# A change to a kernel

A Trainium2 kernel in raw Bass. Each change is traced through the code before it is run; then its result is given, and at the end why.

## The inputs

From the reference program:

~~~python
D_MODEL = 1024
BATCH = 1
SEQ = 512
DEPTH = 1
HEAD_DIM = 64
ROPE_THETA = 10000.0
NORM_EPS = 1e-6
NEG_INF = -1e30
DIFF_HEADS = 4
DIFF_V_DIM = 2 * HEAD_DIM
DIFF_WIDTH = DIFF_HEADS * DIFF_V_DIM
Q_BLOCK = 128
NSA_HEADS = 8
NSA_KV_GROUPS = 2
NSA_HEADS_PER_GROUP = NSA_HEADS // NSA_KV_GROUPS
NSA_WIDTH = NSA_HEADS * HEAD_DIM
KV_COLS = NSA_KV_GROUPS * HEAD_DIM
CMP_BLOCK = 32
CMP_STRIDE = 16
CMP_HIDDEN = 4 * HEAD_DIM
SLC_BLOCK = 64
SLC_TOPK = 16
WINDOW = 512
NSA_Q_BLOCK = 64
N_BRANCHES = 3
MIX_WIDTH = DIFF_WIDTH + NSA_WIDTH
IN_COLS = 2 * DIFF_HEADS * 2 * HEAD_DIM + DIFF_WIDTH + NSA_WIDTH + 6 * KV_COLS + NSA_HEADS * N_BRANCHES
D_FF = ((8 * D_MODEL + 3 * 256 - 1) // (3 * 256)) * 256
DEPTH_2 = 2
N_EVEN = (DEPTH_2 + 1) // 2
N_ODD = DEPTH_2 // 2
D_CONV_A = D_MODEL // 2
N_FOX_HEADS = (D_MODEL // 2) // HEAD_DIM
D_FOX = N_FOX_HEADS * HEAD_DIM
SHORT_CONV_WIDTH = 3
CONFORMER_CONV_WIDTH = 31
BLOCK_Q = 128
_FF_RAW = -(-8 * D_MODEL // 3)
OFF_GB = 0
def setup_inputs(seed=0):
    out = dict(first_inputs(seed))
    for name, value in second_inputs(seed + 1).items():
        if name != "x":
            out[name + "_2"] = value
    return out
def setup_inputs(seed=0):
    import zlib
    import numpy as np
    out = dict(_drawn_inputs(seed))
    spreads = {}
    factors = {'lambda_q2': 8.0,
     'k_cmp_pos': 8.0,
     'b_pw1_2': 5.798,
     'b_dw_2': 3.237,
     'ln_b_2': 6.635,
     'b_pw2_2': 3.814}
    for name, (base, spread) in spreads.items():
        noise = np.random.default_rng([zlib.crc32(name.encode()), seed]).standard_normal(out[name].shape)
        drawn = base * np.exp(spread * noise) if base else spread * noise
        out[name] = jnp.asarray(drawn.astype(out[name].dtype))
    for name, factor in factors.items():
        out[name] = (out[name] * factor).astype(out[name].dtype)
    return out
~~~

## The kernel

This version passes the check below. Parts that the changes do not touch are left out, as marked.

~~~python
import math
from contextlib import ExitStack, contextmanager
import numpy as np
import concourse.bass as bass
from concourse import mybir
P = 128
S = 512
D = 1024
KC = D // P
NB = S // P
HD = 64
F = 2816
FC = F // P
CMP_STRIDE, CMP_LEN = 16, 32
NCMP = (S - CMP_LEN) // CMP_STRIDE + 1
# ... lines 16 to 19 left out
UNIT, DOWN_UNIT = 8, FC // 2
SLOTS, RAW = 4, 4
A_STREAM = ["kc", "vc", "vg0", "vg1", "vg2", "nq0", "nq1", "nq2", "ck0", "cv0", "nq3", "ks", "ck1", "cv1", "kw", "dq0", "ck2", "cv2",
            "dq1", "dq2", "ck3", "cv3", "dq3", "dk0", "w2", "dk1", "dk2", "dk3", "dv0", "dv1", "dv2", "dv3"]
A_CHUNK = {**{f"{w}{c}": 4 * j + c for j, w in enumerate(("dq", "dk", "dv", "nq")) for c in range(4)},
# ... lines 25 to 33 left out
CMP = 32
WOVEN = [f"{w}{c}" for c in range(1, 4) for w in ("gc", "xa", "gb")]
B_ORDER = ["f", "gc0", "xa0", "gb0", "v0", "v1", "v2", "v3"] + [f"{w}{c}" for c in range(4) for w in "qk"] + WOVEN
B_CHUNK = {**{f"{w}{c}": 4 * j + c for j, w in enumerate(("gb", "gc", "xa", "q", "k", "v")) for c in range(4)}, "f": 24}
# ... lines 38 to 47 left out
SEGMENTS = [(UNIT, A_UNITS + KC + 2 * FC), (DOWN_UNIT, 2 * KC),
            (UNIT, len(B_ORDER) + KC + 2 * FC), (DOWN_UNIT, 2 * KC),
            (UNIT, len(CONFORMER) + KC + 2 * FC), (DOWN_UNIT, 2 * KC)]
# ... lines 51 to 74 left out
class Count:
    def __init__(self):
        self.base, self.reg, self.per = {}, None, {}
    def now(self, name, more=0):
        value = self.base.get(name, 0) + more
        return self.reg * self.per[name] + value if self.reg is not None and name in self.per else value
    def take(self, name, n=1):
        self.base[name] = self.base.get(name, 0) + n
        return self.now(name)
# ... lines 84 to 112 left out
FOX_ROUNDS = [r for c in (0, 2) for r in ([(c, 3)], [(c, 0), (c, 2)], [(c + 1, 3)], [(c + 1, 0), (c + 1, 2)], [(c, 1), (c + 1, 1)])]
# ... lines 114 to 126 left out
def of_half(k):
    return slice((k // KC) * H, (k // KC + 1) * H)
def two_blocks(nc, xt, cols_in, tabs_in, angles_in, w8, w11, decay_rows, out):
    ctx = ExitStack()
    with ctx:
        def sb(name, shape, dt=F32, where=None):
            return (where or ctx).enter_context(nc.sbuf_tensor(name, shape, dt))
        def sem(name):
            return ctx.enter_context(nc.semaphore(name))
# ... lines 136 to 139 left out
        raw = sb("raw", [P, RAW, DOWN_UNIT * P])
        w_hi = sb("w_hi", [P, SLOTS, DOWN_UNIT * P], F32R)
        w_lo = sb("w_lo", [P, SLOTS, DOWN_UNIT * P], F32R)
# ... lines 143 to 201 left out
        y_conv = sb("y_conv", [P, 4, S], F32, region)
        padded = sb("padded", [P, S + 2], F32, region)
        read = ExitStack()
        decay = sb("decay", [P, 8, S], F32, read)
        read.close()
        fox_parts = sb("fox_parts", [P, 4, 2, S], F32R, region)
        fox_hi, fox_lo = fox_parts[:, :, 0, :], fox_parts[:, :, 1, :]
        e_fox = sb("e_fox", [P, 2, 4, S], F32, region)
        t_fox = sb("t_fox", [P, 2, 2, S], F32, region)
        neg_max_b = sb("neg_max_b", [P, 32], F32, region)
        row_sum_b = sb("row_sum_b", [P, 32], F32, region)
        inv_sum_b = sb("inv_sum_b", [P, 32], F32, region)
        region.close()
        region = ExitStack()
        forget = sb("forget", [8, 5, S], F32, region)
        region.close()
        region = ExitStack()
        glu = sb("glu", [P, KC, S + TAPS - 1], F32, region)
        y_dw = sb("y_dw", [P, KC, S], F32, region)
        op_hi = sb("op_hi", [P, len(CONV_PE), 2, OP], F32R, region)
        op_lo = sb("op_lo", [P, len(CONV_PE), 2, OP], F32R, region)
        glu_lo = sb("glu_lo", [P, 2, S], F32R, region)
        square_sum = sb("square_sum", [P, S], F32, region)
        ln_mean = sb("ln_mean", [P, NB], F32, region)
        ln_less = sb("ln_less", [P, NB], F32, region)
        region.close()
        psum = ctx.enter_context(nc.psum_tensor("psum", [P, 8, 512], F32))
        STAT_ROW, STAT_COL = 6, 7
        ident = tabs[:, TAB["ident"]:TAB["ident"] + P]
        weights_landed = [sem(f"weights_landed_{j}") for j in range(RAW)]
        x_landed = [sem(f"x_landed_{j}") for j in range(4)]
        cols_landed, tabs_landed, decay_stored, decay_landed, stored = (
            sem(s) for s in ("cols_landed", "tabs_landed", "decay_stored", "decay_landed", "stored"))
        unit_taken, high_split, units_split, first_high, first_half = (
            sem(s) for s in ("unit_taken", "high_split", "units_split", "first_high", "first_half"))
        x_ready, x_final, half_done = sem("x_ready"), sem("x_final"), sem("half_done")
        unit_done, column_added, row_spread, pivot_added, ln_columns, mean_spread = (
            sem(s) for s in ("unit_done", "column_added", "row_spread", "pivot_added", "ln_columns", "mean_spread"))
        lam_summed, hid_turned, cmp_scored, cmp_transposed = (
            sem(s) for s in ("lam_summed", "hid_turned", "cmp_scored", "cmp_transposed"))
        pair_scored, pair_transposed, pair_mixed = (
            sem(s) for s in ("pair_scored", "pair_transposed", "pair_mixed"))
        pair_maxed, coef_ready, pair_copied_dve, head_done = (
            sem(s) for s in ("pair_maxed", "coef_ready", "pair_copied_dve", "head_done"))
        later_set = sem("later_set")
        pair_exped, pair_copied_act, second_weighed, weighed, combined = (
            sem(s) for s in ("pair_exped", "pair_copied_act", "second_weighed", "weighed", "combined"))
        fox_scored, fox_transposed, fox_mixed, o_turned = (sem(s) for s in ("fox_scored", "fox_transposed", "fox_mixed", "o_turned"))
        fox_maxed, fox_coef, fox_copied_dve = (sem(s) for s in ("fox_maxed", "fox_coef", "fox_copied_dve"))
        fox_exped, fox_copied_act, fox_weighed, fox_values = (
            sem(s) for s in ("fox_exped", "fox_copied_act", "fox_weighed", "fox_values"))
        sum_added, squares_added = sem("sum_added"), sem("squares_added")
        evacuated, summed, col_scaled, col_ready, row_ready = (
            sem(s) for s in ("evacuated", "summed", "col_scaled", "col_ready", "row_ready"))
        post_scaled, h_low = sem("post_scaled"), sem("h_low")
        rope_parted_cos = sem("rope_parted_cos")
        set_up, rope_parted, rope_added, angles_scaled = (sem(s) for s in ("set_up", "rope_parted", "rope_added", "angles_scaled"))
        tok_turned, tok_placed, tok_low, vc_read, w2_read, pads_set = (
            sem(s) for s in ("tok_turned", "tok_placed", "tok_low", "vc_read", "w2_read", "pads_set"))
        conv_chunk, glu_low, chunk_joined = sem("conv_chunk"), sem("glu_low"), sem("chunk_joined")
        mean_ready, ln_step, mean_taken = sem("mean_ready"), sem("ln_step"), sem("mean_taken")
        hid_low, cmp_step, cmp_weighed = (sem(s) for s in ("hid_low", "cmp_step", "cmp_weighed"))
        coef_step, diff_step = sem("coef_step"), sem("diff_step")
        hidden, hidden_low, mix_step, forget_step, glu_ready, tapped, centred, normed = (
            sem(s) for s in ("hidden", "hidden_low", "mix_step", "forget_step", "glu_ready", "tapped", "centred", "normed"))
        glu_high, op_placed, conv_moved, ln_squared = (sem(s) for s in ("glu_high", "op_placed", "conv_moved", "ln_squared"))
        h_high, squared, rooted, lam_exped, gates_ready = (
            sem(s) for s in ("h_high", "squared", "rooted", "lam_exped", "gates_ready"))
        hid_read = sem("hid_read")
        rope_shifted, tok_high, v_out, hid_silu, hid_high, cmp_exped, cmp_turned = (
            sem(s) for s in ("rope_shifted", "tok_high", "v_out", "hid_silu", "hid_high", "cmp_exped", "cmp_turned"))
        diff_squared, diff_rooted = sem("diff_squared"), sem("diff_rooted")
        silu_ready, hidden_high, forget_act, sigmoid_ready, ln_silu = (
            sem(s) for s in ("silu_ready", "hidden_high", "forget_act", "sigmoid_ready", "ln_silu"))
# ... lines 276 to 283 left out
        def block_tokens(kind, j, halves):
            a, first = divmod(j, 8)
            return tok_parts[:, kind, a, 8 * a + first:8 * a + first + 8 * (64 * halves - 1) + 1:8]
        def pair_query(step, m):
            kind, n, b, i = step
            half, t = slice(HD * m, HD * m + HD), slice(i * P, (i + 1) * P)
            return dqk[half, n, t] if kind == "diff" else nqk[half, n, t]
        def pair_keys(step, m):
            kind, n, b, i = step
            half, t = slice(HD * m, HD * m + HD), slice(0, (i + 1) * P)
# ... lines 294 to 296 left out
        def _(sp):
            sp.dma_start(cols[:], cols_in).then_inc(cols_landed, 16)
            n = Count()
            at = {UNIT: 0, DOWN_UNIT: 0}
            def load(tiles, source, i, j):
                slot = j % RAW
                if n.base.get("units_split", 0) + 1 > RAW:
                    sp.wait_ge(units_split, n.now("units_split", 1 - RAW))
                n.take("units_split")
                sp.dma_start(raw[:, slot, 0:tiles * P], source[i]).then_inc(weights_landed[slot], 16)
            for tiles, count in SEGMENTS:
                source = w8 if tiles == UNIT else w11
                peel = SLOTS if n.base.get("units_split", 0) == 0 else 0
# ... lines 310 to 315 left out
                    sp.dma_start(angles, angles_in).then_inc(tabs_landed, 16)
                times, rest = divmod(count - peel, SLOTS)
                phase = n.base.get("units_split", 0)
                first = at[tiles] + peel
                with n.loop(sp, times, units_split=SLOTS) as i:
                    for j in range(SLOTS):
                        load(tiles, source, i * SLOTS + (first + j), phase + j)
                for j in range(rest):
                    load(tiles, source, first + times * SLOTS + j, phase + j)
                at[tiles] += count
            for k in range(2 * KC):
                if k in FINAL_BY_DVE:
                    sp.wait_ge(x_final, FINAL_BY_DVE.index(k) + 1)
                else:
                    sp.wait_ge(x_ready, 5 * 2 * KC + sum(j not in FINAL_BY_DVE for j in range(k + 1)))
                sp.dma_start(out[:, k % KC, of_half(k)], x[:, k % KC, of_half(k)]).then_inc(stored, 16)
            sp.wait_ge(stored, 16 * 2 * KC)
        @block.gpsimd
        def _(pool):
            n = Count()
            def split(tiles, j):
                slot, w = j % SLOTS, tiles * P
                pool.wait_ge(weights_landed[j % RAW], n.take(f"landed_{j % RAW}", 16))
                if n.base.get("units", 0) >= SLOTS:
                    pool.wait_ge(unit_done, n.now("units", 1 - SLOTS))
                pool.sem_inc(unit_taken, 1)
                nc.gpsimd.tensor_scalar(w_hi[:, slot, 0:w], raw[:, j % RAW, 0:w], 1.0, 1.0, ALU.mult, ALU.mult)\
                    .then_inc(high_split, 1)
                pool.wait_ge(high_split, n.take("units"))
                nc.gpsimd.tensor_tensor(w_lo[:, slot, 0:w], raw[:, j % RAW, 0:w], w_hi[:, slot, 0:w].bitcast(F32),
# ... lines 346 to 358 stand in the diff
                    if k in by_dve:
                        continue
                    pool.wait_ge(post_scaled, n.now("post_scaled"))
                    part = x[:, k % KC, of_half(k)]
                    nc.gpsimd.tensor_tensor(part, part, tmp_half(k), ALU.add).then_inc(x_ready, 1)
            def add_chunk(k):
                c = LN_ORDER[k]
                pool.wait_ge(centred, k + 1)
                nc.gpsimd.tensor_tensor(total[:], (y_dw[:, LN_ORDER[0], :] if k == 1 else total[:]), y_dw[:, c, :], ALU.add)\
                    .then_inc(sum_added, 1)
                pool.wait_ge(ln_squared, k + 1)
                nc.gpsimd.tensor_tensor(square_sum[:], square_sum[:], squares[:, k % 2, :], ALU.add).then_inc(squares_added, 1)
            def weigh_pairs():
                for t, (kind, head, b, i) in enumerate(STEPS):
                    c, w = step_col(t), (i + 1) * P
                    if combined_by_dve(t):
                        continue
                    pool.wait_ge(coef_ready, t + 1)
                    if kind == "diff":
                        nc.gpsimd.tensor_scalar(e_ring[:, 1, t % 4, 0:w], e_ring[:, 1, t % 4, 0:w], coef[:, c:c + 1],
                                                None, ALU.mult).then_inc(second_weighed, 1)
                        pool.wait_ge(second_weighed, n.take("second_weighed"))
                        nc.gpsimd.tensor_tensor(e_ring[:, 0, t % 4, 0:w], e_ring[:, 0, t % 4, 0:w], e_ring[:, 1, t % 4, 0:w],
                                                ALU.add).then_inc(weighed, 1)
                    else:
                        nc.gpsimd.tensor_tensor(e_ring[:, :, t % 4, 0:w], e_ring[:, :, t % 4, 0:w],
                                                coef[:, c:c + 2].unsqueeze(2).to_broadcast([P, 2, w]), ALU.mult).then_inc(weighed, 1)
            def weigh_fox(rounds):
                for r in rounds:
                    if r >= len(FOX_ROUNDS):
                        continue
                    steps = FOX_ROUNDS[r]
                    pool.wait_ge(fox_coef, r + 1)
                    for k, (step, off) in enumerate(zip(steps, places(steps))):
                        part, c, w = slice(off, off + (step[1] + 1) * P), 2 * (steps_upto(FOX_ROUNDS, r) + k), (step[1] + 1) * P
                        ins = nc.gpsimd.tensor_tensor(e_fox[:, :, r % 4, part], e_fox[:, :, r % 4, part],
                                                      inv_sum_b[:, c:c + 2].unsqueeze(2).to_broadcast([P, 2, w]), ALU.mult)
                    ins.then_inc(fox_weighed, 1)
            ends, u = [], 0
            for tiles, count in SEGMENTS:
                cuts = [(at + TOGETHER, add_norm) for at in NORMS_AT[:-1] if u < at + TOGETHER <= u + count]
                if u == 0:
                    cuts.insert(0, (A_UNITS + SLOTS, weigh_pairs))
                if u == NORMS_AT[1]:
                    first = u + len(B_ORDER) - len(WOVEN) + SLOTS
                    cuts[1:1] = [(first + j, lambda rounds=rounds: weigh_fox(rounds)) for j, rounds in enumerate(WOVEN_ROUNDS)]
                if u == CONFORMER_AT:
                    at_norm = cuts.pop(0)
                    sums = [(u + at, lambda k=k: add_chunk(k)) for k, at in SUM_AFTER.items()]
                    cuts = [at_norm] + sums + cuts
                for at, action in cuts:
                    ends.append((tiles, at, action))
                if (cuts or [(None, None)])[-1][0] != u + count:
                    ends.append((tiles, u + count, None))
                u += count
            for tiles, end, action in ends:
                count = end - n.base.get("units", 0)
                peel = SLOTS if n.base.get("units", 0) == 0 else 0
# ... lines 417 to 423 stand in the diff
                per = {f"landed_{j}": 16 * SLOTS // RAW for j in range(RAW)}
                if times:
                    with n.loop(pool, times, units=SLOTS, **per):
                        for j in range(SLOTS):
                            split(tiles, phase + j)
                for j in range(rest):
                    split(tiles, phase + j)
                if action:
                    action()
            add_norm(FINAL_BY_DVE)
        @block.tensor
        def _(pe):
            n = Count()
            def three(out_ap, lhs, rhs, first, last):
                pe.matmul(out_ap, lhs[0], rhs[0], start=first, stop=False)
                pe.matmul(out_ap, lhs[0], rhs[1], start=False, stop=False)
                return pe.matmul(out_ap, lhs[1], rhs[0], start=False, stop=last)
            def next_unit():
                slot = n.base.get("units_split", 0) % SLOTS
                pe.wait_ge(units_split, n.take("units_split"))
                return [lambda t, w=w: w[:, slot, t * P:(t + 1) * P] for w in (w_hi, w_lo)]
            def next_bank():
                g = n.base.get("group", 0)
                if g >= 4:
                    pe.wait_ge(evacuated, n.now("group", -3))
                n.take("group")
                return g % 4
            def feature_unit(h, tiles=UNIT, first=True, last=True, bank=None, width=S, k_wait=None):
                w = next_unit()
                for t in range(tiles):
                    if k_wait is not None:
# ... lines 455 to 484 left out
            def last_unit(h, tiles, banks, first):
                w = next_unit()
                for t in range(tiles):
                    mm = three(psum[:, banks[0], 0:H], [w[0](t), w[1](t)], [part[:, 0:H] for part in h(t)], first and t == 0, t == tiles - 1)
# ... lines 489 to 493 left out
                for t in range(tiles):
                    mm = three(psum[:, banks[1], H:S], [w[0](t), w[1](t)], [part[:, H:S] for part in h(t)], first and t == 0, t == tiles - 1)
# ... lines 496 to 498 left out
            def opening(order, h):
                banks, units = [], []
                for u in range(OPEN):
                    banks.append(next_bank())
                    if u < OPEN - 1:
                        units.append(next_unit())
                start = n.base.get("h_low", 0)
                n.take("h_low", KC)
                def part(u, t):
                    c = order[t]
                    return three(psum[:, banks[u], :], [units[u][0](c), units[u][1](c)], h(c), t == 0, t == KC - 1)
                for t in range(KC - 2):
                    pe.wait_ge(h_low, start + t + 1)
                    for u in range(OPEN - 1):
                        part(u, t)
                    if t == OPENED_LATE:
                        units.append(next_unit())
                    for k in range(t + 1 if t == OPENED_LATE else 0):
                        part(OPEN - 1, k)
                    if t > OPENED_LATE:
                        part(OPEN - 1, t)
                pe.wait_ge(h_low, start + KC)
                for u in range(OPEN):
                    part(u, KC - 2)
                    part(u, KC - 1).then_inc(unit_done, 1)
            def opening_by_halves():
                banks, units = [], []
                for u in range(TOGETHER):
                    banks.append(next_bank())
                    units.append(next_unit())
                start = n.base["h_low"]
                n.take("h_low", 2 * KC)
                for k in range(2 * KC):
                    t = k % KC
                    pe.wait_ge(h_low, start + k + 1)
                    for u in range(TOGETHER):
                        mm = three(psum[:, banks[u], of_half(k)], [units[u][0](t), units[u][1](t)], [h_hi[:, t, of_half(k)], h_lo[:, t, of_half(k)]],
# ... lines 536 to 550 left out
            def w_out(order=tuple(range(KC)), h=h_of):
# ... lines 552 to 555 left out
                last_unit(h, UNIT, banks, True)
            def swiglu():
                opening_by_halves()
                times = (2 * FC - OPEN) // 4
                with n.loop(pe, times, units_split=4, group=4):
# ... lines 561 to 564 left out
                def hidden_of(part):
                    return lambda t: [g_hi[:, part * DOWN_UNIT + t, :], g_lo[:, part * DOWN_UNIT + t, :]]
                for c in range(KC - 1):
                    bank = next_bank()
                    for part in range(2):
                        if c == 0:
                            pe.wait_ge(hidden_low, start + (part + 1) * DOWN_UNIT)
                        feature_unit(hidden_of(part), DOWN_UNIT, part == 0, part == 1, bank)
                banks = [next_bank(), next_bank()]
                w = next_unit()
                for t in range(DOWN_UNIT):
                    for j in range(2):
                        mm = three(psum[:, banks[j], j * H:(j + 1) * H], [w[0](t), w[1](t)], [part[:, j * H:(j + 1) * H] for part in hidden_of(0)(t)],
# ... lines 578 to 583 left out
            def pair_attention(warm, extra):
                pe.wait_ge(rope_added, len(ROPES))
                for t in range(len(STEPS) + PAIR_MIX):
                    if t < len(STEPS):
# ... lines 588 to 590 left out
                        elif t == 1:
# ... lines 592 to 660 left out
            def fox_scores(r, first):
# ... lines 662 to 667 left out
                for k, (step, off) in enumerate(zip(steps, places(steps))):
                    diagonal = slice(off + step[1] * P, off + (step[1] + 1) * P)
                    for m in range(2):
                        pe.matmul(psum[:, fox_bank(first, m), diagonal], ident16[:], causal16[:], start=k == 0, stop=False, skip_group_check=True)
                for step, off in zip(steps, places(steps)):
                    c, i = step
                    for m in range(2):
                        rows = slice(HD * m, HD * m + HD)
# ... lines 676 to 678 left out
            def fox_mix(r):
# ... lines 680 to 683 left out
                for step, off in zip(steps, places(steps)):
# ... lines 685 to 715 left out
            def free_bank(name):
# ... lines 717 to 720 left out
                elif earlier and earlier[-1] in TOKEN_MAJOR:
                    pe.wait_ge(v_out, TOKEN_MAJOR.index(earlier[-1]) + 1)
                elif earlier:
                    pe.wait_ge({"vc": vc_read, "hidden": hid_read, "turned": hid_silu, "w2": w2_read}[earlier[-1]], 1)
                return A_BANK[name]
            def token_tiles(name, tiles_of_unit, width, first_bank=None):
                k = 0
                for u, tiles in enumerate(tiles_of_unit):
                    slot = n.base.get("units_split", 0) % SLOTS
                    pe.wait_ge(units_split, n.take("units_split"))
                    for t in range(tiles):
                        part = slice(t * width, (t + 1) * width)
                        for b in range(NB):
                            if first_bank is not None:
# ... lines 735 to 737 left out
                            block = slice(b * P, (b + 1) * P)
                            mm = three(psum[:, bank, 0:width], [h_hi[:, k, block], h_lo[:, k, block]],
                                       [w_hi[:, slot, part], w_lo[:, slot, part]], k == 0, k == KC - 1)
# ... lines 741 to 744 left out
            def compress(q):
# ... lines 746 to 748 left out
                for kind in range(2):
                    slot = n.base.get("units_split", 0) % SLOTS
                    pe.wait_ge(units_split, n.take("units_split"))
                    for t in range(4):
                        j, part = 4 * q + t, slice(t * 2 * P, (t + 1) * 2 * P)
                        place = slice(kind * 2 * P, (kind + 1) * 2 * P)
                        pe.matmul(psum[:, A_BANK["hidden"], place], block_tokens(kind, j, 2), w_hi[:, slot, part],
                                  start=j == 0 and kind == 0, stop=False, skip_group_check=True)
                        mm = pe.matmul(psum[0:HD, A_BANK["hidden"], place], block_tokens(kind, j, 1), w_lo[:, slot, part],
                                       start=False, stop=j == 15, skip_group_check=True)
                    mm.then_inc(unit_done, 1)
            def turn_hidden():
                pe.wait_ge(hid_read, 1)
                bank = free_bank("turned")
                for m in range(2):
                    for kind in range(2):
                        place = slice(m * P + kind * HD, m * P + (kind + 1) * HD)
                        mm = pe.matmul(psum[:, bank, place], hid_rows[:, kind, m * P:(m + 1) * P], both_halves[:], start=True, stop=True)
                mm.then_inc(hid_turned, 1)
            def second_layer():
# ... lines 769 to 773 left out
                for g in range(2):
                    part = slice((2 + g) * CMP, (2 + g) * CMP + NCMP)
                    for m in range(2):
                        mm = three(psum[0:NCMP, bank, HD + g * HD:2 * HD + g * HD], [hid_hi[:, m, part], hid_lo[:, m, part]],
                                   [w[0](2 + m)[:, 0:HD], w[1](2 + m)[:, 0:HD]], m == 0, m == 1)
                mm.then_inc(unit_done, 1)
            def cmp_scores(i):
                if i == 0:
                    pe.wait_ge(w2_read, 1)
                    pe.wait_ge(rope_added, ROPES.index("nq3") + 1)
                for head in range(8):
                    g = head // 4
                    mm = pe.matmul(psum[:, 6 + g, CMP * (head % 4):CMP * (head % 4) + NCMP],
                                   nqk[HD * g:HD * g + HD, head % 4, i * P:(i + 1) * P],
                                   k_cmp[HD * g:HD * g + HD, g * CMP:g * CMP + NCMP], start=True, stop=True)
                mm.then_inc(cmp_scored, 1)
            def cmp_turn(i):
                pe.wait_ge(cmp_weighed, i + 1)
                if i:
                    pe.wait_ge(cmp_turned, i)
                for g in range(2):
                    mm = pe.transpose(psum[:, 6 if i == NB - 1 else 0, g * P:(g + 1) * P], e_ring[:, 0, i, g * P:(g + 1) * P], ident)
                mm.then_inc(cmp_transposed, 1)
            def feature(name, k_wait=None):
                feature_unit(h_of, bank=free_bank(name), k_wait=k_wait)
            pe.wait_ge(set_up, 1)
            stay_warm(7, 3)
            pe.wait_ge(set_up, 2)
            pe.matmul(psum[:, 4, 0:2], ones[0:HD, :], lam[0:HD, 0:2], start=True, stop=True).then_inc(lam_summed, 1)
            n.take("h_low", KC)
            n.take("units_split", 2)
            for t in range(KC + 3):
                for u, c in ((0, t), (1, t - 3)):
                    if not 0 <= c < KC:
                        continue
# ... lines 809 to 815 stand in the diff
            pe.wait_ge(lam_exped, 1)
            col_stat()
            for k in token_tiles("vg", (3, 3, 2), VG):
                if k == 1:
                    row_stat()
            feature("nq0")
            feature("nq1")
            feature("nq2")
            compress(0)
            feature("nq3")
            feature("ks")
            compress(1)
            feature("kw")
            feature("dq0")
            compress(2)
            feature("dq1")
            feature("dq2")
            compress(3)
            feature("dq3")
            turn_hidden()
            feature("dk0")
            second_layer()
            feature("dk1")
            cmp_scores(0)
            feature("dk2")
            feature("dk3")
            cmp_turn(0)
            cmp_scores(1)
            for k in token_tiles("dv", (2, 2, 2, 2), 4 * P):
                if k in (3, 5):
# ... lines 846 to 903 left out
        def _(act):
            n = Count()
            def copy(out_ap, in_ap, **kw):
                return nc.scalar.activation(out_ap, in_ap, ACT.Copy, **kw)
# ... lines 908 to 914 left out
            def roots(place=slice(0, NB)):
                act.wait_ge(col_scaled, n.take("col_scaled"))
                nc.scalar.activation(root[:, place], variance[:, place], ACT.Sqrt).then_inc(rooted, 1)
            def last_square(k, j, bias):
                kw = dict(bias=col(bias, KC - 1)) if bias else {}
                act.wait_ge(unit_done if j else half_done, NORMS_AT[k] if j else k + 1)
                place, bank = slice(j * H, (j + 1) * H), n.base["evacuated"] % 4
                nc.scalar.activation(squares[:, 1, place], psum[:, bank, place], ACT.Square, **kw).then_inc(squared, 1)
                n.take("evacuated")
            def outputs(m, k, bias=None):
# ... lines 925 to 931 left out
                roots(slice(0, 2))
            def norm(pre, k, bias=None):
                def high(j):
                    act.wait_ge(x_ready, n.take("x_ready"))
                    copy(h_hi[:, j % KC, of_half(j)], x[:, j % KC, of_half(j)], scale=col(pre, j % KC)).then_inc(h_high, 1)
# ... lines 937 to 940 left out
                roots(slice(2, NB))
# ... lines 942 to 950 left out
            def swiglu(m, k):
                def chunk(f):
# ... lines 953 to 956 left out
                    copy(g_hi[:, f, :], squares[:, 1, :]).then_inc(hidden_high, 1)
# ... lines 958 to 963 left out
            def pair_attention(extra):
                for t in range(len(STEPS) + PAIR_MIX + 2):
                    r = t - PAIR_TURN
                    if 0 <= r < len(STEPS):
# ... lines 968 to 971 left out
                        if STEPS[r][0] == "nsa" and STEPS[r][3] in COPIED_BY_ACT:
                            copy(t_ring[:, r % 2, :, 0:w], psum[:, 4:6, 0:w]).then_inc(pair_copied_act, 1)
                        else:
                            copy(t_ring[:, r % 2, 0, 0:w], psum[:, 4 + (r % 2 if STEPS[r][0] == "diff" else 0), 0:w]).then_inc(pair_copied_act, 1)
# ... lines 976 to 983 left out
                    if NSA_FROM <= r < len(STEPS) and STEPS[r][2:] == (2, 0):
                        head = STEPS[r][1]
                        act.wait_ge(pair_mixed, r + 1)
                        copy(h_hi[:, 4 + head, :], psum[:, 6 + head % 2, :]).then_inc(h_high, 1)
                    extra(t)
            def fox_round(t):
                r = t - FOX_TURN
                if 0 <= r < len(FOX_ROUNDS):
                    w = width(FOX_ROUNDS[r])
                    act.wait_ge(fox_transposed, r + 1)
                    if r >= 2:
                        act.wait_ge(fox_mixed, r - 1)
                    copy(t_fox[:, r % 2, 0, 0:w], psum[:, 4, 0:w]).then_inc(fox_copied_act, 1)
                if t < len(FOX_ROUNDS):
                    steps = FOX_ROUNDS[t]
                    for k, (step, off) in enumerate(zip(steps, places(steps))):
                        done, part = steps_upto(FOX_ROUNDS, t) + k, slice(off, off + (step[1] + 1) * P)
                        for m in range(2):
                            act.wait_ge(fox_maxed, 2 * done + m + 1)
                            nc.scalar.activation(e_fox[:, m, t % 4, part], e_fox[:, m, t % 4, part], ACT.Exp, scale=-1.0,
                                                 bias=neg_max_b[:, 2 * done + m:2 * done + m + 1], accum_out=row_sum_b[:, 2 * done + m:2 * done + m + 1])\
                                .then_inc(fox_exped, 1)
                r = t - FOX_MIX
                if r in FOX_ENDS:
                    act.wait_ge(fox_mixed, r + 1)
                    for c in (FOX_ROUNDS[r][0][0], FOX_ROUNDS[r][1][0]):
                        copy(fox_hi[:, c, :], psum[:, 6 + c % 2, :]).then_inc(h_high, 1)
            def turn_outputs(first, banks, **kw):
                for c in range(4):
                    act.wait_ge(o_turned, n.take("o_turned"))
                    copy(h_hi[:, first + c, :], psum[:, 4 + c % banks, :], **kw).then_inc(h_high, 1)
            act.dma_start(x[:, 0:2, :], xt[:, 0:2, :]).then_inc(x_landed[0], 16)
# ... lines 1016 to 1024 stand in the diff
                if c >= 3:
                    act.wait_ge(summed, c - 2)
                nc.scalar.activation(psum[:, 6 + c % 2, :] if c else total[:], x[:, c, :], ACT.Square).then_inc(squared, 1)
            load_sqrt()
            n.take("summed", KC - 1)
            roots()
            def shift(name):
                r = ROPES.index(name)
                act.wait_ge(rope_parted, r + 1)
                for p in range(0, P, 32):
                    ins = copy(psum[p:p + 32, A_BANK[name], :], tmp[p ^ 32:(p ^ 32) + 32, r % 2, :])
                ins.then_inc(rope_shifted, 1)
            def cmp_exp(i):
                act.wait_ge(cmp_step, 7 * i + (i > 0) + 5)
                nc.scalar.activation(e_ring[:, 0, i, 0:256], e_ring[:, 0, i, 0:256], ACT.Exp).then_inc(cmp_exped, 1)
            def cmp_copy(i):
                act.wait_ge(cmp_transposed, i + 1)
                copy(t_cmp[:, :, i * P:(i + 1) * P], psum[:, 6 if i == NB - 1 else 0, 0:256].rearrange("p (g q) -> p g q", g=2))\
                    .then_inc(cmp_turned, 1)
            shift("kc")
            act.wait_ge(col_ready, 1)
            act.wait_ge(unit_done, a_done("vg2"))
            for b in range(NB):
                bank, scale = A_BANK[f"vg_{b}"], scale_col[:, b:b + 1]
                copy(v_nsa[:, :, b, :], psum[:, bank, 0:2 * P].rearrange("p (w f) -> p w f", w=2), scale=scale)
                copy(gates[:, b, :], psum[:, bank, 2 * P:VG], scale=scale).then_inc(v_out, 1)
            for kind in range(2):
                act.wait_ge(tok_placed, 2 * (kind + 1))
                copy(tok_parts[:, kind, :, 0:S], tok[:, kind, :, :]).then_inc(tok_high, 1)
            shift("nq0")
# ... lines 1055 to 1059 left out
            copy(hid_rows[:].rearrange("p k m -> p (k m)"), psum[:, A_BANK["hidden"], :]).then_inc(hid_read, 1)
# ... lines 1061 to 1064 left out
            copy(hid_hi[:], hid[:]).then_inc(hid_high, 1)
# ... lines 1066 to 1077 left out
            for b in range(NB):
                copy(v_diff[:, b, :], psum[:, A_BANK[f"dv_{b}"], :], scale=scale_col[:, b:b + 1]).then_inc(v_out, 1)
# ... lines 1080 to 1104 left out
            for b in range(NB):
                copy(v_fox[:, b, :], psum[:, 4 + b, :], scale=scale_col[:, b:b + 1]).then_inc(fox_values, 1)
# ... lines 1107 to 1109 left out
            for c in range(4):
# ... lines 1111 to 1113 left out
                copy(h_hi[:, c, :], y_conv[:, c, :]).then_inc(h_high, 1)
# ... lines 1115 to 1124 left out
            def place(c):
# ... lines 1126 to 1129 left out
                copy(psum[:, HIGH_BANK, :].bitcast(F32R), glu[:, c, TAPS - 1:]).then_inc(glu_high, 1)
                for g in range(2):
                    rows, others = slice(g * HD, (g + 1) * HD), slice((1 - g) * HD, (2 - g) * HD)
                    high = glu[rows, c, TAPS - 1:]
                    copy(op_hi[rows, j, g, TAPS - 1:OP], high[:, 0:OP - TAPS + 1]).then_inc(op_placed, 1)
                    copy(op_hi[others, j, g, TAPS - 1 - SHIFT:OP], high).then_inc(op_placed, 1)
# ... lines 1136 to 1138 left out
                    copy(op_lo[rows, j, g, TAPS - 1:OP], low[:, 0:OP - TAPS + 1]).then_inc(op_placed, 1)
                    copy(op_lo[others, j, g, TAPS - 1 - SHIFT:OP], low).then_inc(op_placed, 1)
            def move(c):
                for g in range(2):
                    rows, others = slice(g * HD, (g + 1) * HD), slice((1 - g) * HD, (2 - g) * HD)
                    act.wait_ge(unit_done, CONFORMER_AT + CONFORMER.index(f"c{c}{'ab'[g]}") + 1)
                    copy(y_dw[rows, c, REACH:S], psum[others, n.base["evacuated"] % 4, 0:S - REACH]).then_inc(conv_moved, 1)
# ... lines 1146 to 1178 left out
            for c in range(KC):
# ... lines 1180 to 1185 left out
                copy(h_hi[:, c, :], squares[:, c % 2, :]).then_inc(h_high, 1)
# ... lines 1187 to 1191 left out
            roots(slice(2, NB))
            act.wait_ge(x_ready, 1)
        @block.vector
        def _(dve):
# ... lines 1196 to 1216 left out
            def low_part(c, pre, place=slice(0, S)):
                dve.wait_ge(h_high, n.take("h_high"))
                v.scalar_tensor_tensor(h_lo[:, c, place], x[:, c, place], col(pre, c), h_hi[:, c, place].bitcast(F32),
                                       ALU.mult, ALU.subtract).then_inc(h_low, 1)
# ... lines 1221 to 1227 left out
            def last_out(m, j, bias):
                dve.wait_ge(squared, n.take("squared"))
                place = slice(j * H, (j + 1) * H)
# ... lines 1231 to 1236 left out
            def norm(m, post, pre, units, bias=None):
# ... lines 1238 to 1250 left out
                def add(k):
                    dve.wait_ge(post_scaled, scaled_base + k + 1)
                    part = x[:, k % KC, of_half(k)]
                    v.tensor_tensor(part, part, tmp_half(k), ALU.add).then_inc(x_ready if pre else x_final, 1)
# ... lines 1255 to 1257 left out
                half_variance(2, slice(0, 2))
                last_out(m, 0, bias)
                half_inverse(slice(0, 2))
# ... lines 1261 to 1266 left out
                n.take("unit_done", units)
                last_out(m, 1, bias)
                if pre:
                    scale(3)
                    low(1)
                    half_variance(1, slice(2, NB))
                    low(2)
                    scale(4)
                    half_inverse(slice(2, NB))
# ... lines 1276 to 1289 left out
                else:
                    half_variance(1, slice(2, NB))
                    scale(3)
                    half_inverse(slice(2, NB))
# ... lines 1294 to 1310 left out
            def outputs(m, units, bias=None):
                for c in range(KC - 1):
                    source = group(units)
# ... lines 1314 to 1318 left out
            def swiglu(m):
                def chunk(f):
# ... lines 1321 to 1326 left out
                    v.tensor_tensor(g_lo[:, f, :], squares[:, 1, :], g_hi[:, f, :].bitcast(F32), ALU.subtract)\
# ... lines 1328 to 1334 left out
            def low_of_bank(c, bank, scale=None):
                dve.wait_ge(h_high, n.take("h_high"))
                hi = h_hi[:, c, :].bitcast(F32)
                if scale is not None:
                    ins = v.scalar_tensor_tensor(h_lo[:, c, :], psum[:, bank, :], scale, hi, ALU.mult, ALU.subtract)
                else:
                    ins = v.tensor_tensor(h_lo[:, c, :], psum[:, bank, :], hi, ALU.subtract)
# ... lines 1342 to 1388 left out
            def fox_round(t, first):
# ... lines 1390 to 1396 left out
                if t < len(FOX_ROUNDS):
# ... lines 1398 to 1403 left out
                    for k, (step, off) in enumerate(zip(steps, places(steps))):
# ... lines 1405 to 1408 left out
            def fox_ends(t):
                if t < len(FOX_ROUNDS):
                    part = slice(2 * steps_upto(FOX_ROUNDS, t), 2 * steps_upto(FOX_ROUNDS, t + 1))
                    dve.wait_ge(fox_exped, part.stop)
                    v.reciprocal(inv_sum_b[:, part], row_sum_b[:, part]).then_inc(fox_coef, 1)
                r = t - FOX_MIX
                if r in FOX_ENDS:
                    for c in (FOX_ROUNDS[r][0][0], FOX_ROUNDS[r][1][0]):
                        dve.wait_ge(h_high, n.take("h_high"))
                        v.tensor_tensor(fox_lo[:, c, :], psum[:, 6 + c % 2, :], fox_hi[:, c, :].bitcast(F32), ALU.subtract).then_inc(h_low, 1)
# ... lines 1419 to 1443 left out
            v.tensor_tensor(lam[:, 4:5], lam[:, 3:4], lam[:, 2:3], ALU.subtract).then_inc(set_up, 1)
# ... lines 1445 to 1459 left out
            def rope_sum(name):
# ... lines 1461 to 1464 left out
                if name == "kc":
                    for g in range(2):
                        half = slice(g * HD, (g + 1) * HD)
# ... lines 1468 to 1477 left out
            def place_vc():
                dve.wait_ge(unit_done, a_done("vc"))
                bank = psum[:, A_BANK["vc"], :]
                for g in range(2):
                    half = slice(g * HD, (g + 1) * HD)
# ... lines 1483 to 1496 left out
            def low_tokens(kind):
                dve.wait_ge(tok_high, kind + 1)
                dve.wait_ge(pads_set, 1)
                v.tensor_tensor(tok_parts[:, kind, :, S:2 * S], tok[:, kind, :, :], tok_parts[:, kind, :, 0:S].bitcast(F32), ALU.subtract)\
                    .then_inc(tok_low, 1)
            def cmp_softmax(i):
# ... lines 1503 to 1518 left out
                v.tensor_tensor(e, e, cmp_small[:, 0, i, :].unsqueeze(2).to_broadcast([P, 8, 32]), ALU.subtract).then_inc(cmp_step, 1)
# ... lines 1520 to 1540 left out
            v.tensor_tensor(hid_lo[:], hid[:], hid_hi[:].bitcast(F32), ALU.subtract).then_inc(hid_low, 1)
# ... lines 1542 to 1560 left out
            def diff_norm(t):
# ... lines 1562 to 1572 left out
                if 33 <= t < 33 + 2 * NB and t % 2 == 1:
                    b = (t - 33) // 2
                    dve.wait_ge(diff_step, NB + 2)
                    part = o_diff[:, b, :].rearrange("p (h e) -> p h e", h=4)
                    v.tensor_tensor(part, part, diff_ms[:, 1, 4 * b:4 * b + 4].unsqueeze(2).to_broadcast([P, 4, P]), ALU.mult)\
# ... lines 1578 to 1584 left out
            def forget_gates(bank):
# ... lines 1586 to 1595 left out
                v.tensor_tensor(forget[:, 1, :], forget[:, 0, :], forget[:, 4, :], ALU.subtract).then_inc(forget_step, 1)
# ... lines 1597 to 1642 left out
            for j, name in enumerate(WOVEN):
# ... lines 1644 to 1659 left out
                elif name[:2] == "gb":
                    conv_first(c)
            conv_rest(3)
            for c in range(4):
                dve.wait_ge(h_high, n.take("h_high"))
                v.tensor_tensor(h_lo[:, c, :], y_conv[:, c, :], h_hi[:, c, :].bitcast(F32), ALU.subtract).then_inc(h_low, 1)
# ... lines 1666 to 1674 left out
            def conv_taps(count):
                acc = psum[:, TAP_BANK, :]
                for t in range(n.base.get("taps", 0), n.take("taps", count)):
                    c, k = divmod(t, TAPS)
                    if k == 0:
# ... lines 1680 to 1682 left out
                        elif c:
# ... lines 1684 to 1698 left out
            def glu_chunk(c, taps=0):
# ... lines 1700 to 1708 left out
                if c in CONV_PE:
# ... lines 1710 to 1714 left out
                    v.tensor_tensor(glu_lo[:, j % 2, :], glu[:, c, TAPS - 1:], psum[:, HIGH_BANK, :], ALU.subtract).then_inc(glu_low, 1)
            def conv_out(c):
                j = c - CONV_PE[0]
                for g in range(2):
                    rows = slice(g * HD, (g + 1) * HD)
# ... lines 1720 to 1760 left out
            def less_mean(c):
                v.tensor_tensor(y_dw[:, c, :], y_dw[:, c, :], psum[:, HIGH_BANK, :], ALU.subtract).then_inc(mean_taken, 1)
# ... lines 1763 to 1766 left out
            for c in range(KC + 1):
# ... lines 1768 to 1774 left out
                if c:
                    dve.wait_ge(h_high, n.take("h_high"))
                    v.tensor_tensor(h_lo[:, c - 1, :], squares[:, (c - 1) % 2, :], h_hi[:, c - 1, :].bitcast(F32), ALU.subtract)\
# ... lines 1778 to 1786 left out
    which, sign = np.arange(P) % 32, np.where(np.arange(P) % HD < 32, 1.0, -1.0)[:, None]
# ... lines 1788 to 1814 left out
def lay_out(a):
# ... lines 1816 to 1821 left out
    all8 = slice(0, 8)
# ... lines 1823 to 1835 left out
    chunk = {name: slice(A_CHUNK[name] * P, (A_CHUNK[name] + 1) * P) for name in ("vs", "vw")}
    vg = np.concatenate([of_rows[:, :, chunk["vs"]], of_rows[:, :, chunk["vw"]], of_rows[:, :, 22 * P:22 * P + 24]], axis=2)
    for name in A_STREAM:
# ... lines 1839 to 1841 left out
        elif name[:2] == "vg":
            wide.append(stack_rows(list(vg[3 * j:min(3 * j + 3, KC)])))
        elif name[:2] == "dv":
# ... lines 1845 to 1848 left out
    def swiglu(gate, up, w_down):
        for f in range(FC):
            wide.extend([tiles_of(gate, all8, f), tiles_of(up, all8, f)])
        for c in range(KC):
            down.extend([tiles_of(w_down, slice(DOWN_UNIT * h, DOWN_UNIT * (h + 1)), c) for h in range(2)])
# ... lines 1854 to 1858 left out
    for name in B_ORDER:
        if name[0] == "v":
            j, columns = int(name[1]), slice(B_CHUNK["v0"] * P, (B_CHUNK["v3"] + 1) * P)
# ... lines 1862 to 1893 left out
    for j, name in enumerate(("lambda_q1", "lambda_k1", "lambda_q2", "lambda_k2")):
        cols[0:HD, COL["lam"] + j] = a[name][0]
    angles, tables = shape_tables()
    return {
        "in_xt": np.ascontiguousarray(a["x"][0].reshape(S, KC, P).transpose(2, 1, 0)),
        "in_cols": cols, "in_tables": tables, "in_angles": angles,
        "in_wide": np.ascontiguousarray(np.stack(wide)).reshape(len(wide), P, UNIT * P),
# ... lines 1901 to 1915 left out
~~~

## The check

Each version is built for the chip and then run in the instruction-level simulator with its race detector on. The run must end, and the outputs must be finite and agree with the reference within bounds. A version can fail by a data race, a semaphore race, a deadlock, NaN or inf, wrong values, a read of memory that it has not written, or a refusal by the build. The simulator fills memory that was never written with NaN and refuses most reads of bytes that still belong to an earlier tile.

## Change 1, to the kernel above

~~~diff
--- before.py
+++ after.py
@@ -346,13 +346,16 @@
                                         ALU.subtract).then_inc(units_split, 1)
             def split_first(tiles):
                 w = tiles * P
-                pool.wait_ge(weights_landed[0], n.take("landed_0", 16))
-                pool.sem_inc(unit_taken, 1)
-                for part, high_done, low_done in ((slice(0, w // 2), first_high, first_half), (slice(w // 2, w), high_split, units_split)):
-                    nc.gpsimd.tensor_scalar(w_hi[:, 0, part], raw[:, 0, part], 1.0, 1.0, ALU.mult, ALU.mult).then_inc(high_done, 1)
-                    pool.wait_ge(high_done, 1)
-                    nc.gpsimd.tensor_tensor(w_lo[:, 0, part], raw[:, 0, part], w_hi[:, 0, part].bitcast(F32), ALU.subtract).then_inc(low_done, 1)
-                n.take("units")
+                halves = (slice(0, w // 2), first_high, first_half), (slice(w // 2, w), high_split, units_split)
+                for j in range(2):
+                    pool.wait_ge(weights_landed[j], n.take(f"landed_{j}", 16))
+                    pool.sem_inc(unit_taken, 1)
+                    for part, high_done, low_done in halves:
+                        if j == 0 and high_done is first_high:
+                            nc.gpsimd.tensor_scalar(w_hi[:, j, part], raw[:, j, part], 1.0, 1.0, ALU.mult, ALU.mult).then_inc(high_done, 1)
+                        pool.wait_ge(high_done, j + 1)
+                        nc.gpsimd.tensor_tensor(w_lo[:, j, part], raw[:, j, part], w_hi[:, j, part].bitcast(F32), ALU.subtract).then_inc(low_done, 1)
+                    n.take("units")
             def add_norm(by_dve=(0,)):
                 for k in range(2 * KC):
                     n.take("post_scaled")
@@ -417,7 +420,7 @@
                 for j in range(peel):
                     if j == 0:
                         split_first(tiles)
-                    else:
+                    elif j > 1:
                         split(tiles, j)
                 times, rest = divmod(count - peel, SLOTS)
                 phase = n.base.get("units", 0)
@@ -809,7 +812,7 @@
                     if u == 0:
                         pe.wait_ge(h_low, c + 1)
                     if c in (0, KC // 2):
-                        pe.wait_ge(units_split if u or c else first_half, u + 1)
+                        pe.wait_ge(units_split if c else first_half, u + 1)
                     mm = three(psum[:, u, :], [w_hi[:, u, c * P:(c + 1) * P], w_lo[:, u, c * P:(c + 1) * P]], h_of(c), c == 0, c == KC - 1)
                     if c == KC - 1:
                         mm.then_inc(unit_done, 1)
@@ -1016,9 +1019,18 @@
             act.wait_ge(set_up, 1)
             copy(spare[:], ones[:, 0:1])
             act.wait_ge(cols_landed, 16)
+            early = slice(0, UNIT * HD), slice(UNIT * HD, UNIT * P)
             for c in range(KC):
                 act.wait_ge(x_landed[c // 2], 16)
                 copy(h_hi[:, c, :], x[:, c, :], scale=col("attn_pre", c)).then_inc(h_high, 1)
+                if c == 1:
+                    act.wait_ge(weights_landed[0], 16)
+                    copy(w_hi[:, 0, early[1]], raw[:, 0, early[1]]).then_inc(high_split, 1)
+                if c == 5:
+                    act.wait_ge(weights_landed[1], 16)
+                    copy(w_hi[:, 1, early[0]], raw[:, 1, early[0]]).then_inc(first_high, 1)
+                if c == 7:
+                    copy(w_hi[:, 1, early[1]], raw[:, 1, early[1]]).then_inc(high_split, 1)
             act.wait_ge(lam_summed, 1)
             nc.scalar.activation(lam[:, 2:4], psum[:, 4, 0:2], ACT.Exp).then_inc(lam_exped, 1)
             for c in range(KC):
~~~

### Trace

1. Hunks in order.
 - Hunk 1, `split_first`: loops over slots 0 and 1. It touches `raw`, `w_hi`, `w_lo`, `weights_landed[0..1]`, `unit_taken`, `first_high`, `first_half`, `high_split` and `units_split`. The engine's `tensor_scalar` now runs only for slot 0, first half.
 - Hunk 2: the peel loop skips `split` for j = 1.
 - Hunk 3: the tensor queue's wait for c = 0 becomes `first_half` for u = 1 as well.
 - Hunk 4: ScalarE writes three quarters of `w_hi` slots 0 and 1 and increments `high_split`, `first_high`, `high_split`.

2. Extents. In `split_first`, w = 8·128 = 1024, so the halves are 0:512 and 512:1024. In ScalarE, `UNIT * HD` = 8·64 = 512 and `UNIT * P` = 1024, so `early` gives the same two halves. Slot 0 first half comes from the pool, slot 0 second half from ScalarE at c = 1, slot 1 first half at c = 5, slot 1 second half at c = 7. All four quarters have a writer, and none has two.

3. Operand legality. The ScalarE copies read fp32 SBUF and write F32R SBUF at 2 KiB-aligned offsets. The kernel already has `copy(h_hi[...], x[...])` into an F32R high part, so the dtype pair is the same. ScalarE may read and write SBUF. No new tensor is allocated.

4. Counter bookkeeping on the pool. `n.take("landed_0", 16)` and `n.take("landed_1", 16)` each return 16 and are taken once. `n.take("units")` runs twice, leaving 2. Hunk 2 then goes: j = 0 calls `split_first`, j = 1 does nothing, j = 2 and 3 call `split`. For j = 2, `pool.wait_ge(high_split, n.take("units"))` waits for 3. The increments are ScalarE's two and the pool's own third, so the numbers fit. For j = 3 it is 4, and the loop after the peel starts from units = 4 as before. `unit_taken` still gets one increment per unit.

5. Is `high_split` shared safely? ScalarE increments it to 1 (c = 1) and 2 (c = 7) in program order on one strict FIFO queue. The pool waits for 1, then for 2, and only after meeting 2 issues the `tensor_scalar` of unit 2 that raises it to 3. The pool's own increment therefore cannot arrive before either of ScalarE's. Each of the values 1, 2, 3 has a single source, which clears this semaphore.

6. Now `first_high`, by hand. Pool, j = 0, first half: `tensor_scalar(w_hi[:, 0, 0:512], ...).then_inc(high_done, 1)`, then `pool.wait_ge(high_done, j + 1)`, which is `first_high >= 1`. ScalarE at c = 5: `copy(w_hi[:, 1, early[0]], raw[:, 1, early[0]]).then_inc(first_high, 1)`. Two engines now increment one semaphore. Question: does anything hold ScalarE's increment until the pool's has been seen?
 - ScalarE's waits up to c = 5, as printed: `set_up >= 1`, `cols_landed`, `x_landed[0..2]`, `weights_landed[0]`, `weights_landed[1]`.
 - None is `first_high`, `first_half` or `units_split`, the semaphores that follow the pool's slot 0 split.
 - `weights_landed[1]` comes from SP's `load`, which waits on `units_split` only when `units_split + 1 > RAW`. With RAW = 4 that begins with the fifth unit, so the load of unit 1 has no such gate.
 - The lines around the peel loads (310 to 315) and some of ScalarE's opening lines are left out, so a gate through `unit_taken` on an x or weight DMA cannot be ruled out. The increment of `unit_taken` to 1 stands before the pool's `tensor_scalar`, so a gate on 1 would not order the two increments either. Only a gate on 2 would.

7. Consequence. On a schedule where both weights and the x chunks land before the pool finishes its 512-column `tensor_scalar`, ScalarE can raise `first_high` to 1 first. The pool's wait for 1 is then met by ScalarE's write of slot 1, and the following `tensor_tensor(w_lo[:, 0, part], raw[:, 0, part], w_hi[:, 0, part].bitcast(F32), ALU.subtract)` reads slot 0's high part without its producer having signalled. The Trainium skill's GPSIMD page says that completion gates only what waits on the instruction's semaphore and does not hold back the next Pool instruction, so queue order is no completion guarantee here. In simulated time the pool probably wins: ScalarE must first run six h_hi copies and one weight copy. The finding is about order, which timing does not supply.

8. Wait for 2 on `first_high` (j = 1): both increments are needed, whichever came first, so slot 1's first half is ready when it passes. Only the wait for 1 is ambiguous.

9. Tensor queue. The waits are u = 0: `first_half >= 1` at c = 0, `units_split >= 1` at c = 4; u = 1: `first_half >= 2` at c = 0, `units_split >= 2` at c = 4. The pool alone increments both, in the sequence first_half 1, units_split 1, first_half 2, units_split 2. Each of the later ops is issued after a wait on a high part, though no printed wait on the previous low op's completion stands between them. All increments of each semaphore come from one engine, in issue order, as before the change. PE's view of the ScalarE-written `w_hi` reaches it through the pool, which waited on `high_split` or `first_high` before each low subtraction.

10. Reuse of `raw` and `w_hi`. SP reloads slot 0 for unit 4 after `units_split >= 1`, which the pool signals only after seeing `high_split >= 1`, hence after ScalarE's read of `raw[:, 0, 512:1024]`. Slot 1 is reloaded after `units_split >= 2`, which follows `first_high >= 2` and `high_split >= 2`. Rewriting `w_hi` slot 0 waits on `unit_done`. These close.

11. Can it hang? ScalarE waits only on landings and set-up in the printed loop, so its three increments always arrive unless a hidden DMA gate needs `unit_taken >= 3`; the pool reaches that only after ScalarE's c = 7. The printed lines show no such gate. PE's u = 1 tiles start at t = 3 and wait until ScalarE's c = 5 copy, which does not wait on PE.

12. Weighing. Values, extents and counts are right, and the likely timing gives correct numbers. The fault is `first_high`, where `wait_ge(first_high, 1)` can be met by either of two unordered increments from different engines. A detector of orderings should report that as a semaphore race early in the opening, and before any wrong value appears. A data race on `w_hi` slot 0 is the same fault seen from memory and ranks second. A pass would require a hidden gate that puts ScalarE's c = 5 increment after the pool's increment. The forecast is a semaphore race.

Verdict before the run: it fails with a semaphore race (chance of passing: 17 in 100).

### Result

The version failed with a semaphore race.

~~~text
SemaphoreRace: Activation (I-8729) increments semaphore 116:first_high from 1 to 2 and is not ordered after Pool (I-397)'s wait for it >= 1, which can be met by Pool (I-395) (incremented it to 1) and also by this update: on hardware the wait may pass after either.
~~~

## Trying a fix

Step 6 found this. Pool (I-395) is slot 0's `tensor_scalar`, I-397's wait is `pool.wait_ge(high_done, j + 1)` for 1, and Activation (I-8729) is the copy at `c == 5`. That copy must follow I-395's increment; waiting for `first_high` at 1 supplies this and keeps the counts.

~~~diff
--- before.py
+++ after.py
@@ -1029,4 +1029,5 @@
                 if c == 5:
                     act.wait_ge(weights_landed[1], 16)
+                    act.wait_ge(first_high, 1)
                     copy(w_hi[:, 1, early[0]], raw[:, 1, early[0]]).then_inc(first_high, 1)
                 if c == 7:
~~~

ScalarE's increment now follows Pool's, which is all that Pool's wait for 1 counts, so only slot 0's first half can meet that wait. `high_split` already has ordered updates, and no count or allocation changes. Pool reaches its first `tensor_scalar` after `weights_landed[0]` alone, so the new wait closes no printed cycle. The remaining risk is a hidden load gate on `unit_taken` or a hidden use of the early weight slots; a pass is likelier. Chance of passing: 83 in 100.

The patched version passed the check.

The pass confirms that ScalarE's increment of `first_high` is now ordered and that the added wait closes no cycle, through left-out lines either; the patched version was not run on a chip. The patch cures the fault. It gives up an overlap: slot 1's early copy, and the `h_hi` copies behind it on ScalarE's queue, can no longer run before Pool's first `tensor_scalar` has finished. The printed lines show no second place to mend.

## Why change 1 failed

An increment that a wait for at least a count did not count is safe when it is ordered after the wait, or after the increments that the wait counted. The race message applies this rule. Before the change, Pool alone incremented `first_high`, and once, so the wait for 1 had one possible source.

Harm on a chip is unclear. The message says that the wait may pass after either increment on hardware. The GPSIMD page's stale-read warning, however, is for partitions that a different core wrote, and here writer and reader both cover all partitions of `w_hi`, so each core reads its own.

The trace in hindsight. The forecast was right. Step 6 decided it, with the order of the two increments left open by the printed lines.

Step 3's "2 KiB-aligned offsets" is false for slot 1: `DOWN_UNIT` is 11, so a slot of `w_hi` or `raw` spans 11·128·4 = 5632 bytes, and slot 1's halves start 5632 and 7680 bytes into the tensor. Nothing depends on it, since the operands need only start at a multiple of their 4-byte element.

Steps 6 and 11 rested on left-out lines. The message settles step 6: no hidden gate orders the two increments. It also bears out step 7's guess that the pool increments first. The pass of the patched version fits step 11, which expected no hang from a hidden gate, and step 5's clearance of `high_split`, whose updates the patch leaves alone. Step 12's data race on `w_hi` slot 0 would be the same fault seen from memory, and the patched version passes without it.

To carry over. When part of one engine's work moves to a second engine that keeps incrementing the first engine's semaphore, check for every wait below the final count whether the second engine's increment could arrive first; if nothing orders it after that wait or after the increments that the wait counts, make the second engine wait for those increments first, or give it its own semaphore.
